# A change to a kernel

A Trainium2 kernel in raw Bass for eight cores. Each change is traced through the code before it is run; then its result is given, and at the end why.

## The inputs

From the reference program:

~~~python
D_MODEL = 1024
BATCH = 1
SEQ = 512
DEPTH = 1
MEM_LEN = 256
MLA_HEADS = 8
MLA_Q_RANK = 256
MLA_KV_RANK = 128
MLA_NOPE = 64
MLA_ROPE = 32
MLA_V = 64
ROPE_THETA = 10000.0
SB_HEADS = 8
SB_HEAD_DIM = 64
X_HEADS = 4
X_HEAD_DIM = 128
D_FF = -(-8 * D_MODEL // (3 * 256)) * 256
Q_BLOCK = 128
EPS = 1e-6
SB_WIDTH = SB_HEADS * SB_HEAD_DIM
IN_SPLITS = (MLA_Q_RANK, MLA_KV_RANK, MLA_ROPE, SB_WIDTH, SB_WIDTH, SB_WIDTH, D_MODEL, D_MODEL)
D_IN = MLA_Q_RANK + MLA_KV_RANK + MLA_ROPE + 3 * SB_WIDTH + 2 * D_MODEL
kernel_name = "hybrid_mla_stickbreaking_gated_block"
_drawn_inputs = setup_inputs
def setup_inputs(seed: int = 0) -> dict:
    key = jax.random.key(seed)
    ks = jax.random.split(key, 24)
    def w(k, shape, fan_in):
        return jax.random.normal(k, shape, jnp.float32) * (fan_in ** -0.5)
    def gain(k, shape):
        return 1.0 + 0.01 * jax.random.normal(k, shape, jnp.float32)
    L = DEPTH
    return {
        "x": jax.random.normal(ks[0], (BATCH, SEQ, D_MODEL), jnp.float32),
        "mem": jax.random.normal(ks[1], (BATCH, MEM_LEN, D_MODEL), jnp.float32),
        "positions": jnp.broadcast_to(jnp.arange(SEQ, dtype=jnp.int32)[None, :], (BATCH, SEQ)),
        "g_mix": gain(ks[2], (L, D_MODEL)),
        "w_in": w(ks[3], (L, D_MODEL, D_IN), D_MODEL),
        "b_gate": 0.01 * jax.random.normal(ks[4], (L, 2, D_MODEL), jnp.float32),
        "g_q_lat": gain(ks[5], (L, MLA_Q_RANK)),
        "w_uq": w(ks[6], (L, MLA_Q_RANK, MLA_HEADS * (MLA_NOPE + MLA_ROPE)), MLA_Q_RANK),
        "g_kv_lat": gain(ks[7], (L, MLA_KV_RANK)),
        "w_ukv": w(ks[8], (L, MLA_KV_RANK, MLA_HEADS * (MLA_NOPE + MLA_V)), MLA_KV_RANK),
        "w_a_proj": w(ks[9], (L, MLA_HEADS * MLA_V, D_MODEL), MLA_HEADS * MLA_V),
        "w_b_proj": w(ks[10], (L, SB_WIDTH, D_MODEL), SB_WIDTH),
        "w_o": w(ks[11], (L, D_MODEL, D_MODEL), D_MODEL),
        "g_x": gain(ks[12], (L, D_MODEL)),
        "g_mem": gain(ks[13], (L, D_MODEL)),
        "w_xq": w(ks[14], (L, D_MODEL, X_HEADS * X_HEAD_DIM), D_MODEL),
        "w_xkv": w(ks[15], (L, D_MODEL, 2 * X_HEADS * X_HEAD_DIM), D_MODEL),
        "w_xo": w(ks[16], (L, X_HEADS * X_HEAD_DIM, D_MODEL), X_HEADS * X_HEAD_DIM),
        "g_ffn": gain(ks[17], (L, D_MODEL)),
        "w_gate": w(ks[18], (L, D_MODEL, D_FF), D_MODEL),
        "w_up": w(ks[19], (L, D_MODEL, D_FF), D_MODEL),
        "w_down": w(ks[20], (L, D_FF, D_MODEL), D_FF),
        "g_final": gain(ks[21], (D_MODEL,)),
    }
def setup_inputs(seed=0):
    import zlib
    import numpy as np
    out = dict(_drawn_inputs(seed))
    spreads = {}
    factors = {'g_mix': 8.0,
     'b_gate': 8.0,
     'g_q_lat': 8.0,
     'g_kv_lat': 8.0,
     'g_x': 8.0,
     'g_mem': 8.0,
     'g_ffn': 8.0,
     'g_final': 5.482}
    for name, (base, spread) in spreads.items():
        noise = np.random.default_rng([zlib.crc32(name.encode()), seed]).standard_normal(out[name].shape)
        drawn = base * np.exp(spread * noise) if base else spread * noise
        out[name] = __import__('jax').numpy.asarray(drawn.astype(out[name].dtype))
    for name, factor in factors.items():
        out[name] = (out[name] * factor).astype(out[name].dtype)
    return out
~~~

## The kernel

This version passes the check below. Parts that the changes do not touch are left out, as marked.

~~~python
from contextlib import ExitStack
import concourse.bass as bass
import numpy as np
from concourse import mybir
from concourse.alu_op_type import AluOpType as ALU
F32 = mybir.dt.float32
F32R = mybir.dt.float32r
I32 = mybir.dt.int32
ACT = mybir.ActivationFunctionType
AX_X = mybir.AxisListType.X
CORES = 8
P = 128
S = 512
OWN = S // CORES
D = 1024
KD = D // P
NT = S // P
MEM = 256
NH, NOPE, ROPE, DV = 8, 64, 32, 64
QK = NOPE + ROPE
QR, KVR = 256, 128
# ... lines 22 to 29 left out
MLA_SCALE = QK ** -0.5
# ... lines 31 to 34 left out
KB = 1024
C_CQ, C_CKV, C_SBQ = 0, QR, QR + KVR + ROPE
C_SBK, C_SBV = C_SBQ + 512, C_SBQ + 1024
C_G = C_SBV + 512
VC = (KVR + ROPE + 512) // 2
VREST = VC - KVR - ROPE
# ... lines 41 to 62 stand in the diff
SLOT += [CYCLE[n % len(CYCLE)] for n in range(U_END - len(SLOT))]
TURN = [SLOT[:u + 1].count(SLOT[u]) for u in range(U_END)]
def build(nc, x, xo, mem, small, ukv, stream, out):
    with ExitStack() as ctx:
        arena0 = 16512
        at = [arena0]
        def sb_at(name, shape, dt, off):
            size = int(np.prod(shape[1:])) * 4
            assert off + size <= 229344, (name, off, size)
            return nc.alloc_sbuf_tensor_at(name, shape, dt, offset=off)
        def sb(name, shape, dt=F32):
            off = at[0]
            at[0] += (int(np.prod(shape[1:])) * 4 + 31) // 32 * 32
            return sb_at(name, shape, dt, off)
        def region(size):
            off = at[0]
# ... lines 79 to 89 left out
        eps_c, half_pi_c, one_c = consts[:, 0:1], consts[:, 1:2], consts[:, 2:3]
        rs_own, rs_q, rs_x, rs_xs, rs_f = (sb(n, [P, 1]) for n in ("rs_own", "rs_q", "rs_x", "rs_xs", "rs_f"))
# ... lines 92 to 104 left out
        h_own = sb("h_own", [P, KD, OWN])
# ... lines 106 to 108 left out
        sig = sb("sig", [P, 16, OWN])
# ... lines 110 to 115 left out
        dve_row = [sb(f"dve_row{n}", [P, S]) for n in range(3)]
# ... lines 117 to 119 left out
        c0 = at[0]
        mask_mla = sb("mask_mla", [P, S])
        c_raw = sb("c_raw", [P, NT, KVR + ROPE])
        kr_tmp, kr_one, kr = sb("kr_tmp", [P, NT, ROPE]), sb("kr_one", [P, NT, ROPE]), sb("kr", [P, NT, PAIRS, ROPE])
        cn_t, kr_t, q_abs = (sb(n, [P, S]) for n in ("cn_t", "kr_t", "q_abs"))
        q_rope = sb("q_rope", [P, 2, OWN])
        q_diag = sb("q_diag", [P, PAIRS, P])
        at[0] = max(at[0], c0 + 16 * KB)
        mask_sb = sb("mask_sb", [P, NT, OWN])
        cn = sb("cn", [P, NT, KVR])
        sbq_diag = sb("sbq_diag", [P, PAIRS, P])
        w_kv = sb("w_kv", [P, 1024])
        c1 = at[0]
        a0 = region(32 * KB)
        x_t, h_lo = sb_at("x_t", [P, KD, S], F32, a0), sb_at("h_lo", [P, KD, S], F32R, a0)
        h_hi = sb_at("h_hi", [P, KD, S], F32R, a0 + 16 * KB)
        probs, p_t, stick, sp = (sb_at(n, [P, NT, S], F32, a0 + 8 * KB * i) for i, n in enumerate(("probs", "p_t", "stick", "sp")))
        sp_after = [sb_at(f"sp_after{n}", [P, S], F32, a0 + 8 * KB + 2 * KB * n) for n in range(2)]
        sp_lo = sb_at("sp_lo", [P, NT, S], F32R, a0 + 24 * KB)
        after_lo = [sb_at(f"after_lo{n}", [P, S], F32R, a0 + 8 * KB + 2 * KB * n) for n in range(2)]
        o_lat = sb_at("o_lat", [P, S], F32, a0 + 12 * KB)
        xk, xv = sb_at("xk", [P, XH, MEM], F32, a0), sb_at("xv", [P, 2, S], F32, a0 + 4 * KB)
        b0 = region(16 * KB)
# ... lines 143 to 149 stand in the diff
        mem_t, mem_lo = sb_at("mem_t", [P, KD, MEM], F32, at[0]), sb("mem_lo", [P, KD, MEM], F32R)
        rs_mem = sb("rs_mem", [P, MEM])
        xq_t = sb_at("xq_t", [P, XH, OWN], F32, at[0])
        mem_sq = sb("mem_sq", [P, MEM])
        xout_t = sb_at("xout_t", [P, XH, OWN], F32, at[0])
        mem_sum = sb("mem_sum", [P, MEM])
        w_raw, w_lo = [], []
        for s in range(RING):
            off = region(8 * KB)
            w_raw.append(sb_at(f"w_raw{s}", [P, 2048], F32, off))
            w_lo.append(sb_at(f"w_lo{s}", [P, 2048], F32R, off))
        assert c1 - c0 >= 24 * KB
        spare = [slot_x, slot_m, slot_h, c0, c0 + 8 * KB, c0 + 16 * KB, b0, a0 + 8 * KB, a0 + 16 * KB, a0 + 24 * KB, b0 + 8 * KB]
# ... lines 163 to 165 left out
        ps = [ctx.enter_context(nc.psum_tensor(f"ps{b}", [P, S], F32)) for b in range(8)]
# ... lines 167 to 173 left out
        unit_done, stat_mm, rs_ok = sem("unit_done"), sem("stat_mm"), sem("rs_ok")
# ... lines 175 to 181 left out
        kt_mm, cn_t_ok, kr_t_ok, sbk_mm, sbk_ok, q_abs_mm, q_abs_ok = map(
            sem, ("kt_mm", "cn_t_ok", "kr_t_ok", "sbk_mm", "sbk_ok", "q_abs_mm", "q_abs_ok"))
        sbq_row_ok, sbq_mm, sbq_ok = map(sem, ("sbq_row_ok", "sbq_mm", "sbq_ok"))
        s_mm, s_min_ok, e_ok, p_ok, p_t_mm, pt_act_ok, pt_dve_ok = map(
            sem, ("s_mm", "s_min_ok", "e_ok", "p_ok", "p_t_mm", "pt_act_ok", "pt_dve_ok"))
        o_lat_mm, o_lat_ok, uv_mm, oa_ok = map(sem, ("o_lat_mm", "o_lat_ok", "uv_mm", "oa_ok"))
        g_row_ok, g_mm, g_bias_ok, g_exp_ok, sig_ok = map(sem, ("g_row_ok", "g_mm", "g_bias_ok", "g_exp_ok", "sig_ok"))
        z_mm, z_ok, l_ok, sp_ok, sums_ok, w_mm, a_ok, pvb_mm, ob_ok = map(
            sem, ("z_mm", "z_ok", "l_ok", "sp_ok", "sums_ok", "w_mm", "a_ok", "pvb_mm", "ob_ok"))
        mem_stat, mn_ok, mem_hi_ok, mem_lo_ok, xv_ok, xk_ok = map(sem, ("mem_stat", "mn_ok", "mem_hi_ok", "mem_lo_ok", "xv_ok", "xk_ok"))
# ... lines 192 to 200 left out
        def fl(ap):
            return ap.bitcast(F32)
# ... lines 203 to 214 left out
        class Steps:
            def __init__(self, eng, s):
                self.eng, self.sem, self.n = eng, s, 0
            def link(self, ins):
                ins.then_inc(self.sem, 1)
                self.n += 1
                self.eng.wait_ge(self.sem, self.n)
        def arrived(eng, u):
            eng.wait_ge(raw_in[SLOT[u]], 16 * TURN[u])
# ... lines 224 to 227 left out
        def _(sp_q):
            def unit(u):
                if SLOT[u] in SLOT[:u]:
                    sp_q.wait_ge(unit_done, max(v for v in range(u) if SLOT[v] == SLOT[u]) + 1)
                elif SLOT[u] >= S_MORE:
                    sp_q.wait_ge(pvb_mm, 2)
                elif SLOT[u] >= S_EARLY:
                    sp_q.wait_ge(uv_mm, 1)
                    sp_q.wait_ge(z_ok, NT)
# ... lines 237 to 243 stand in the diff
                        part = stream[OFFS[u] + i * P * c // 2:OFFS[u] + (i + 1) * P * c // 2]
                        sp_q.dma_start(w_raw[SLOT[u]][:, i * c // 2:(i + 1) * c // 2], part.rearrange("(p c) -> p c", p=P)).then_inc(done, 16)
                    return
                sp_q.dma_start(w_raw[SLOT[u]][:, 0:c], stream[OFFS[u]:OFFS[u + 1]].rearrange("(p c) -> p c", p=P)).then_inc(raw_in[SLOT[u]], 16)
            def x_chunk(c):
                k0, k1 = X_CHUNKS[c]
                sp_q.dma_start(x_t[:, k0:k1, :], x[P * k0 * S:P * k1 * S].rearrange("(p k n) -> p k n", p=P, n=S)).then_inc(x_in[c], 16)
            def va_piece(s, p):
                k0, k1 = V_PIECES[s][p]
                done = va_in[s][p] if p < len(va_in[s]) else raw_in[s]
                sp_q.dma_start(w_raw[s][:, k0 * VC:k1 * VC],
# ... lines 255 to 261 left out
            sp_q.dma_start(xo_t[:, :, :], xo).then_inc(xo_in, 16)
            for u in range(2, U_END):
                unit(u)
                if u == SPLIT[2]:
                    sp_q.dma_start(par[:, R_QROW:R_END], small[:, R_QROW:R_END]).then_inc(rows_in, 16)
                if u == U_SBQ:
                    sp_q.dma_start(w_kv[:, :], ukv).then_inc(ukv_in, 16)
                    sp_q.dma_start(mem_t[:, :, :], mem).then_inc(mem_in, 16)
            for i in range(2):
                f = slice(4 * i, 4 * i + 4)
                sp_q.wait_ge(y_ok, i + 1)
                sp_q.dma_start(out[:, f, :], y_t[:, f, :]).then_inc(y_out, 16)
            sp_q.wait_ge(y_out, 32)
        @block.tensor
        def _(pe):
# ... lines 277 to 280 left out
            def by_depth(u, acts, bank, n, k_first=0, kts=4, start=True, stop=True):
# ... lines 282 to 287 left out
                last.then_inc(unit_done, 1)
# ... lines 289 to 291 left out
            def by_columns(u, acts, bank, k_first, start, stop, n=S):
                arrived(pe, u)
                w = w_raw[SLOT[u]]
                kts = 2048 // (2 * n)
                for kk in range(kts):
                    for i in range(2):
                        c = (2 * kk + i) * n
                        last = pe.matmul(ps[bank][i * OWN:(i + 1) * OWN, 0:n], acts[:, k_first + kk, :], w[:, c:c + n],
                                         start=start and kk == 0, stop=stop and kk == kts - 1)
                last.then_inc(unit_done, 1)
# ... lines 302 to 310 left out
            def two_units(u, acts, ready, banks, k_first, start, between):
# ... lines 312 to 315 left out
                quarter(u, acts, banks[1], k_first, 1, start, False).then_inc(unit_done, 1)
                between()
                quarter(u + 1, acts, banks[1], k_first + 2, 1, False, True).then_inc(unit_done, 1)
# ... lines 319 to 329 left out
            def flip(bank, row, n):
                for k in range(n):
                    last = pe.transpose(ps[bank][:, tok(k)], row[:, tok(k)], ident[:, :])
                return last
# ... lines 334 to 367 left out
            flip(7, act_row[0], 2).then_inc(cq_mm, 1)
# ... lines 369 to 372 left out
            pe.wait_ge(g_row_ok, 1)
            flip(7, dve_row[2], 4).then_inc(g_mm, 1)
# ... lines 375 to 377 left out
            def mem_keys(s, bank, first=0, steps=2 * KD):
                u = SPLIT[s]
                pe.wait_ge(lo_ok, split_count(s))
                for n in range(first, first + steps):
                    h, k = n // KD, n % KD
                    c = slice((h * KD + k) * P, (h * KD + k + 1) * P)
                    last = three(ps[bank][:, h * MEM:(h + 1) * MEM], w_hi[HI_SLOT[s]][:, c], w_lo[SLOT[u]][:, c],
                                 mem_hi[:, k, :], mem_lo[:, k, :], k == 0, k == KD - 1)
                if first + steps == 2 * KD:
                    last.then_inc(unit_done, 1)
            def mem_values(s, bank, first=0, steps=2 * KD):
                u = SPLIT[s]
                pe.wait_ge(lo_ok, split_count(s))
                for n in range(first, first + steps):
                    t, k = n // KD, n % KD
                    c = slice(k * 256, (k + 1) * 256)
                    last = three(ps[bank][:, t * 256:(t + 1) * 256], mem_hi[:, k, tok(t)], mem_lo[:, k, tok(t)],
                                 w_hi[HI_SLOT[s]][:, c], w_lo[SLOT[u]][:, c], k == 0, k == KD - 1)
                if first + steps == 2 * KD:
                    last.then_inc(unit_done, 1)
# ... lines 398 to 406 left out
            last.then_inc(unit_done, 1)
            pe.wait_ge(cn_ok, NT)
# ... lines 409 to 417 left out
            def sb_keys(u, s, m, bank):
                pe.wait_ge(lo_ok, split_count(s))
                for k in range(KD):
                    c = slice((m * KD + k) * P, (m * KD + k + 1) * P)
                    last = three(ps[bank][:, :], w_hi[HI_SLOT[s]][:, c], w_lo[SLOT[u]][:, c], h_hi[:, k, :], h_lo[:, k, :],
                                 k == 0, k == KD - 1)
                last.then_inc(unit_done if m else sbk_mm, 1)
# ... lines 425 to 427 left out
            pe.wait_ge(g_bias_ok, 1)
            flip(7, act_row[1], 4).then_inc(nope_mm, 1)
            pe.wait_ge(rope_row_ok, 1)
            flip(6, dve_row[0], 2).then_inc(rope_mm, 1)
            pe.wait_ge(sbv_b_ok, 4)
            sb_keys(U_SBK, 4, 1, 3)
# ... lines 434 to 436 left out
            pe.wait_ge(q_diag_ok, 2)
            pe.wait_ge(ukv_in, 16)
            for i in range(PAIRS):
                last = pe.matmul(ps[5][:, tok(i)], w_kv[:, tok(i)], q_diag[:, i, :], start=True, stop=True)
# ... lines 441 to 449 stand in the diff
            for i in range(PAIRS):
                if i >= 2:
                    pe.wait_ge(sbk_ok, i - 1)
                pe.matmul(ps[i][:, :], q_abs[:, tok(i)], cn_t[:, :], start=True, stop=False)
# ... lines 454 to 487 stand in the diff
            def add_product(t, w, hi, lo):
                pe.matmul(ps[t][:, :], w[:, :], hi, start=False, stop=True, skip_group_check=True)
                return pe.matmul(ps[t][:, :], w[:, :], lo, start=False, stop=True, skip_group_check=True)
            pe.wait_ge(tri_ok, 2)
            for n, t in enumerate((3, 2, 1, 0)):
# ... lines 493 to 496 left out
                if n >= 2:
                    pe.wait_ge(after_lo_ok, n - 1)
                    last = add_product(t, ones_r, after_hi[n - 2][:, :], after_lo[n - 2][:, :])
# ... lines 500 to 507 left out
            def values_product(n, t, pairs):
                for i in pairs:
                    bank = 6 if i < 2 else 3
# ... lines 511 to 531 left out
            for j in range(2):
                for part in range(2):
                    last = quarter(U_WO + j, m_t, 2 + part, 2 * j, part, j == 0, False)
                last.then_inc(unit_done, 1)
# ... lines 536 to 545 left out
            flip(6, act_row[1], 2).then_inc(xq_mm, 1)
# ... lines 547 to 568 left out
            def turn(b):
# ... lines 570 to 572 left out
                flip(3 + b % 2, act_row[b % 2], FN[b] // P).then_inc(f_mm, 1)
# ... lines 574 to 610 left out
            last.then_inc(unit_done, 1)
# ... lines 612 to 615 left out
        def _(act):
            steps = Steps(act, act_step)
            def inv_rms(dst, src, size):
                steps.link(act.activation(dst, src, ACT.Ln, scale=1.0 / size, bias=eps_c[0:dst.shape[0], :]))
                act.activation(dst, dst, ACT.Exp, scale=-0.5).then_inc(rs_ok, 1)
# ... lines 621 to 623 left out
            def split_hi(s, pieces=1, piece=0):
                u = SPLIT[s]
                if s < 2 and piece < V_PIECES[s][-1][0]:
                    act.wait_ge(va_in[s][[k0 <= piece < k1 for k0, k1 in V_PIECES[s]].index(True)], 16)
                else:
                    arrived(act, u)
                if HI_SLOT[s] in HI_SLOT[:s]:
                    act.wait_ge(unit_done, max(SPLIT[n] for n in range(s) if HI_SLOT[n] == HI_SLOT[s]) + 1)
                c = UNITS[u][1] // pieces
                part = slice(piece * c, (piece + 1) * c)
                act.activation(w_hi[HI_SLOT[s]][:, part], w_raw[SLOT[u]][:, part], ACT.Copy).then_inc(hi_ok, 1)
# ... lines 635 to 637 left out
            act.activation(tri_r[:, :], neg_tri[:, :], ACT.Copy).then_inc(tri_ok, 1)
            act.activation(ones_r[:, :], neg_ones[:, :], ACT.Copy).then_inc(tri_ok, 1)
            act.wait_ge(small_in, 16)
            for k in range(KD):
                act.wait_ge(x_in[X_CHUNK[k]], 16)
                act.activation(h_hi[:, k, :], x_t[:, k, :], ACT.Copy, scale=par[:, R_MIX + k:R_MIX + k + 1]).then_inc(h_hi_ok, 1)
# ... lines 644 to 652 left out
            act.wait_ge(unit_done, 2)
            for t in range(NT):
                act.wait_ge(c_raw_ok, t + 1)
                act.activation(sbv[:, t, 0:VREST], ps[t][:, KVR + ROPE:VC], ACT.Copy, scale=rs_tok[:, t:t + 1]).then_inc(sbv_a_ok, 1)
            act.wait_ge(stat_mm, 2)
            inv_rms(rs_own[:, :], ps[6][:, 0:1], D)
            act.wait_ge(unit_done, U_CQ + 1)
            act.activation(act_row[0][:, 0:QR], ps[5][:, 0:QR], ACT.Copy, scale=rs_own[:, :]).then_inc(cq_row_ok, 1)
# ... lines 661 to 666 left out
            act.activation(cos_t[:, :, :], turns[:, :, :], ACT.Sin, bias=half_pi_c).then_inc(trig_ok, 1)
# ... lines 668 to 672 left out
            def rest_out(t):
                act.activation(sbv[:, t, VREST:S], ps[t][:, 0:VC], ACT.Copy, scale=rs_tok[:, t:t + 1]).then_inc(sbv_b_ok, 1)
            act.wait_ge(unit_done, SPLIT[3] + 1)
# ... lines 676 to 678 left out
            act.wait_ge(unit_done, U_UQ + 1)
            act.activation(act_row[1][:, :], ps[5][:, :], ACT.Copy, scale=rs_q[:, :]).then_inc(qn_row_ok, 1)
            rest_out(2)
            rest_out(3)
            split_hi(5)
            act.wait_ge(kt_mm, 1)
            act.activation(cn_t[:, :], ps[0][:, :], ACT.Copy).then_inc(cn_t_ok, 1)
            act.wait_ge(sbk_mm, 1)
            act.activation(sbk[:, 0, :], ps[2][:, :], ACT.Copy).then_inc(sbk_ok, 1)
            act.wait_ge(unit_done, U_SBK + 1)
            act.activation(sbk[:, 1, :], ps[3][:, :], ACT.Copy).then_inc(sbk_ok, 1)
            act.wait_ge(q_abs_mm, 1)
            act.wait_ge(mem_stat, 1)
            act.activation(q_abs[:, :], ps[5][:, :], ACT.Copy).then_inc(q_abs_ok, 1)
            inv_rms(rs_mem[:, :], ps[1][:, 0:MEM], D)
# ... lines 694 to 700 stand in the diff
                act.activation(xk[:, 2 * n:2 * n + 2, :], ps[bank][:, :].rearrange("p (h n) -> p h n", h=2), ACT.Copy).then_inc(xk_ok, 1)
            def values_out(u, n, bank):
                act.wait_ge(unit_done, u + 1)
                act.activation(xv[:, :, 256 * n:256 * (n + 1)], ps[bank][:, :].rearrange("p (t n) -> p t n", t=2), ACT.Copy).then_inc(xv_ok, 1)
            act.wait_ge(mn_ok, 1)
            act.activation(mem_hi[:, :, :], mem_t[:, :, :], ACT.Copy).then_inc(mem_hi_ok, 1)
            for i in range(PAIRS):
# ... lines 708 to 722 stand in the diff
            def sums_hi(n):
                act.wait_ge(sums_ok, n + 1)
                act.activation(after_hi[n][:, :], sp_after[n][:, :], ACT.Copy).then_inc(after_hi_ok, 1)
            for n, t in enumerate((3, 2, 1, 0)):
                act.wait_ge(z_ok, n + 1)
                steps.link(act.activation(stick[:, t, :], ps[t][:, :], ACT.Abs))
                steps.link(act.activation(stick[:, t, :], stick[:, t, :], ACT.Exp, scale=-1.0))
# ... lines 730 to 735 stand in the diff
            def row_out(i, bank):
                act.activation(act_row[0][:, i * 256:(i + 1) * 256], ps[bank][:, 0:256], ACT.Copy).then_inc(row_ok, 1)
            def rows_out(left, u, banks):
                act.wait_ge(left_mm, left)
                row_out(0, banks[0])
                act.wait_ge(unit_done, u + 1)
                row_out(1, banks[1])
            for n, t in enumerate((3, 2, 1, 0)):
                act.wait_ge(w_mm, n + 1)
                act.activation(stick[:, t, :], ps[t][:, :], ACT.Exp).then_inc(a_ok, 1)
                if n == 1:
                    act.wait_ge(unit_done, U_A + 2)
                    for i in range(2):
                        c = slice(i * 256, (i + 1) * 256)
                        act.activation(act_row[0][:, c], ps[4][:, c], ACT.Copy).then_inc(row_ok, 1)
# ... lines 751 to 762 left out
            act.wait_ge(unit_done, U_XQ + 2)
            act.activation(act_row[1][:, 0:256], ps[4][:, 0:256], ACT.Copy).then_inc(xq_row_ok, 1)
# ... lines 765 to 767 left out
            for h in range(2):
                act.activation(xp[:, h, :], ps[2][:, h * MEM:(h + 1) * MEM], ACT.Exp,
                               bias=stat_x[:, 4 + h:5 + h], scale=rs_xs[:, :], accum_out=stat_x[:, 8 + h:9 + h]).then_inc(xe_ok, 1)
            act.wait_ge(xt_mm, 1)
            act.activation(xp_t[:, :, :], ps[0][:, :].rearrange("p (k n) -> p k n", k=4), ACT.Copy).then_inc(xp_t_ok, 1)
# ... lines 773 to 777 left out
            def hidden_exp(b):
# ... lines 779 to 782 left out
                act.activation(f_e[b % 2][:, 0:n, :], gate_up(b)[:, :, 0, :], ACT.Exp, scale=-1.0).then_inc(f_exp_ok, 1)
            for b in range(NFB):
                if b:
                    hidden_exp(b - 1)
                act.wait_ge(unit_done, min(U_F + 4 * b + 4, U_DN))
                act.activation(act_row[b % 2][:, 0:FN[b]], ps[b % 2][:, 0:FN[b]], ACT.Copy, scale=rs_f[:, :]).then_inc(f_row_ok, 1)
            hidden_exp(NFB - 1)
            for i in range(2):
                act.wait_ge(unit_done, U_END - 1 + i)
# ... lines 792 to 796 left out
        def _(pool):
# ... lines 798 to 810 left out
            pool.wait_ge(cn_ok, NT)
            pool.wait_ge(small_in, 16)
            pool.wait_ge(rows_in, 16)
            pool.tensor_scalar(mask_mla[:, :], par[:, R_KROW:R_KROW + S], par[:, R_QI:R_QI + 1], NEG, ALU.is_gt, ALU.mult).then_inc(masks_ok, 1)
            for t in range(NT):
                pool.tensor_scalar(mask_sb[:, t, :], par[:, R_QROW:R_QROW + OWN], par[:, R_KI + t:R_KI + t + 1], NEG, ALU.is_le, ALU.mult).then_inc(masks_ok, 1)
# ... lines 817 to 825 left out
        def _(dve):
            steps = Steps(dve, dve_step)
            def split_lo(s, pieces=1, piece=0):
                u = SPLIT[s]
                c = UNITS[u][1] // pieces
                part = slice(piece * c, (piece + 1) * c)
                dve.wait_ge(hi_ok, split_count(s, piece))
                dve.tensor_tensor(w_lo[SLOT[u]][:, part], w_raw[SLOT[u]][:, part], fl(w_hi[HI_SLOT[s]][:, part]), ALU.subtract).then_inc(lo_ok, 1)
# ... lines 834 to 839 left out
            for k in range(KD):
# ... lines 841 to 843 left out
                dve.scalar_tensor_tensor(out=h_lo[:, k, :], in0=x_t[:, k, :], scalar=par[:, R_MIX + k:R_MIX + k + 1],
                                         in1=fl(h_hi[:, k, :]), op0=ALU.mult, op1=ALU.subtract).then_inc(h_ok, 1)
# ... lines 846 to 850 left out
            dve.tensor_tensor(h_own[:, :, :], xo_t[:, :, :], gain(R_MIX, KD), ALU.mult).then_inc(h_own_ok, 1)
# ... lines 852 to 856 left out
            dve.wait_ge(unit_done, 2)
            for t in range(NT):
                dve.tensor_scalar(c_raw[:, t, :], ps[t][:, 0:KVR + ROPE], rs_tok[:, t:t + 1], None, ALU.mult).then_inc(c_raw_ok, 1)
# ... lines 860 to 864 left out
            steps.link(dve.tensor_copy(pos_f[:, :], par[:, R_POS:R_POS + NT + 1].bitcast(I32)))
            steps.link(dve.tensor_tensor(a, par[:, R_FREQ:R_FREQ + ROPE].unsqueeze(1).to_broadcast([P, NT + 1, ROPE]),
                                         pos_f[:, :].unsqueeze(2).to_broadcast([P, NT + 1, ROPE]), ALU.mult))
            for unit in (4096.0, 1.0):
                steps.link(dve.tensor_scalar(tn, a, 1.0 / (2 * np.pi * unit), magic, ALU.mult, ALU.add))
                steps.link(dve.tensor_scalar(tn, tn, magic, unit, ALU.subtract, ALU.mult))
                for c in (c1, c2, c3):
                    steps.link(dve.scalar_tensor_tensor(out=a, in0=tn, scalar=-c, in1=a, op0=ALU.mult, op1=ALU.add))
# ... lines 873 to 881 stand in the diff
            dve.wait_ge(rs_ok, 2)
            split_lo(3)
            dve.wait_ge(cq_mm, 1)
            dve.reduce_sum(cq_sum[:, :, :], halves_of(7, 2), AX_X).then_inc(cq_sum_ok, 1)
            dve.wait_ge(cq_sum_ok, 1)
            dve.tensor_tensor(cq_t[:, :, :], cq_sum[:, :, :], gain(R_Q, 2), ALU.mult).then_inc(cq_t_ok, 1)
            def rope(out, tmp, src, trig):
                h = ROPE // 2
                dve.tensor_tensor(tmp(0, h), src(h, ROPE), trig(sin_t, 0, h), ALU.mult)
                dve.tensor_tensor(tmp(h, ROPE), src(0, h), trig(sin_t, h, ROPE), ALU.mult)
                steps.link(dve.tensor_tensor(out, src(0, ROPE), trig(cos_t, 0, ROPE), ALU.mult))
                return dve.tensor_tensor(out, out, tmp(0, ROPE), ALU.add)
            dve.wait_ge(trig_ok, 2)
            dve.wait_ge(c_raw_ok, NT)
            rope(kr_one[:, :, :], lambda i, j: kr_tmp[:, :, i:j], lambda i, j: c_raw[:, :, KVR + i:KVR + j],
                 lambda tr, i, j: tr[:, 0:NT, i:j]).then_inc(kr_ok, 1)
            dve.wait_ge(kr_ok, 1)
            dve.tensor_copy(kr[:, :, :, :], kr_one[:, :, :].unsqueeze(2).to_broadcast([P, NT, PAIRS, ROPE])).then_inc(kr_ok, 1)
            dve.wait_ge(rs_ok, 3)
# ... lines 901 to 907 stand in the diff
            dve.wait_ge(unit_done, U_UQ + 1)
            steps.link(dve.tensor_scalar(dve_row[2][:, 0:NH * ROPE], ps[6][:, 0:NH * ROPE], rs_q[:, :], None, ALU.mult))
            heads = [t[:, 0:NH * ROPE].rearrange("p (h d) -> p h d", h=NH) for t in (dve_row[0], rope_tmp, dve_row[2])]
            rope(heads[0], lambda i, j: heads[1][:, :, i:j], lambda i, j: heads[2][:, :, i:j],
                 lambda tr, i, j: tr[:, NT:NT + 1, i:j].to_broadcast([P, NH, j - i])).then_inc(rope_row_ok, 1)
            dve.tensor_scalar(dve_row[1][:, :], ps[4][:, :], rs_own[:, :], None, ALU.mult).then_inc(sbq_row_ok, 1)
            def diagonal(dst, bank, done):
                for half in range(2):
                    r = slice(half * OWN, (half + 1) * OWN)
                    dve.reduce_sum(dst[r, :, r], halves_of(bank, PAIRS, r), AX_X).then_inc(done, 1)
            dve.tensor_scalar(rs_z[:, :], rs_tok[:, :], SB_SCALE, None, ALU.mult).then_inc(rs_z_ok, 1)
            dve.wait_ge(kt_mm, 2)
            dve.tensor_copy(kr_t[:, :], ps[1][:, :]).then_inc(kr_t_ok, 1)
            split_lo(5)
# ... lines 922 to 925 left out
            dve.reduce_sum(q_rope[:, :, :], halves_of(6, 2), AX_X).then_inc(q_rope_ok, 1)
            dve.wait_ge(sbq_mm, 1)
            diagonal(sbq_diag, 7, sbq_ok)
            dve.wait_ge(rs_ok, 5)
            for k in range(KD):
# ... lines 931 to 941 stand in the diff
            dve.wait_ge(e_ok, PAIRS)
# ... lines 943 to 957 stand in the diff
                z = ps[t][:, :].rearrange("p (h n) -> p h n", h=NH)
                dve.scalar_tensor_tensor(out=z, in0=z, scalar=rs_z[:, t:t + 1],
                                         in1=mask_sb[:, t:t + 1, :].to_broadcast([P, NH, OWN]), op0=ALU.mult, op1=ALU.add).then_inc(z_ok, 1)
            def softplus(n):
                t = 3 - n
                dve.wait_ge(l_ok, n + 1)
                dve.scalar_tensor_tensor(out=sp[:, t, :], in0=ps[t][:, :], scalar=0.0, in1=stick[:, t, :],
                                         op0=ALU.max, op1=ALU.add).then_inc(sp_ok, 1)
                if n in (1, 2):
                    dve.wait_ge(sp_ok, n + 1)
                    if n == 2:
                        dve.wait_ge(sums_ok, 1)
                    earlier = sp[:, 3, :] if n == 1 else sp_after[0][:, :]
                    dve.tensor_tensor(sp_after[n - 1][:, :], sp[:, t, :], earlier, ALU.add).then_inc(sums_ok, 1)
            def soft_lo(n):
                t = 3 - n
                dve.wait_ge(sp_hi_ok, n + 1)
                if n < 3:
                    dve.wait_ge(sums_ok, max(n, 1))
                dve.tensor_tensor(sp_lo[:, t, :], sp[:, t, :], fl(sp_hi[t][:, :]), ALU.subtract).then_inc(sp_lo_ok, 1)
            def sums_lo(n):
                dve.wait_ge(after_hi_ok, n + 1)
# ... lines 980 to 993 stand in the diff
            sums_lo(1)
            soft_lo(3)
            dve.wait_ge(unit_done, U_XV + 1)
            dve.tensor_copy(xv[:, :, 0:256], ps[7][:, :].rearrange("p (t n) -> p t n", t=2)).then_inc(xv_ok, 1)
            def halves(n):
# ... lines 999 to 1004 stand in the diff
                dve.wait_ge(pvb_mm, g + 1)
                for half in range(2):
                    r = slice(half * OWN, (half + 1) * OWN)
                    dve.tensor_copy(ob_t[r, 2 * g:2 * g + 2, :],
                                    ps[bank][r, 0:2 * P].rearrange("p (i n) -> p i n", i=2)[:, :, r]).then_inc(ob_ok, 1)
            split_lo(8)
            dve.wait_ge(m_a_ok, 2)
            for i, f in halves(2):
                steps.link(dve.tensor_tensor(m_t[:, f, :], cut((7, 6)[i], 4), sig[:, KD + 4 * i:KD + 4 * i + 4, :], ALU.mult))
                dve.tensor_tensor(m_t[:, f, :], m_t[:, f, :], m_a[:, f, :], ALU.add).then_inc(m_ok, 1)
            split_lo(9)
            def residual(n, new, old, banks, added, h, row, done=None):
                for i, f in halves(n):
                    dve.tensor_tensor(new[:, f, :], cut(banks[i], 4), old[:, f, :], ALU.add).then_inc(added, 1)
                    dve.wait_ge(added, i + 1)
                    ins = dve.tensor_tensor(h[:, f, :], new[:, f, :], gain(row + 4 * i, 4), ALU.mult)
# ... lines 1021 to 1032 left out
            dve.tensor_scalar(stat_x[:, 4:6], stat_x[:, 0:2], rs_xs[:, :], -1.0, ALU.mult, ALU.mult).then_inc(xmax_ok, 1)
            dve.wait_ge(xe_ok, 2)
            steps.link(dve.reciprocal(stat_x[:, 12:14], stat_x[:, 8:10]))
            for h in range(2):
                dve.tensor_scalar(xp[:, h, :], xp[:, h, :], stat_x[:, 12 + h:13 + h], None, ALU.mult).then_inc(xp_ok, 1)
            for g, bank in enumerate((1, 4)):
                dve.wait_ge(xpv_mm, g + 1)
                dve.tensor_copy(xout_t[:, 2 * g:2 * g + 2, :], cut(bank, 2)).then_inc(xout_ok, 1)
# ... lines 1041 to 1043 left out
            for b in range(NFB):
# ... lines 1045 to 1050 left out
                dve.tensor_tensor(f_t[:, 4 * b:4 * b + n, :], gate_up(b)[:, :, 1, :], s, ALU.mult).then_inc(f_ok, 1)
            steps.link(residual(5, x4_t, x3_t, (7, 2), x4_ok, y_t, R_FINAL))
            dve.wait_ge(rs_ok, 8)
            for i in range(2):
                f = slice(4 * i, 4 * i + 4)
                dve.tensor_tensor(y_t[:, f, :], y_t[:, f, :], rs_end[:, :].unsqueeze(1).to_broadcast([P, 4, OWN]), ALU.mult).then_inc(y_ok, 1)
def kernel(x, mem, positions, g_mix, w_in, b_gate, g_q_lat, w_uq, g_kv_lat, w_ukv, w_a_proj, w_b_proj, w_o, g_x, g_mem,
# ... lines 1058 to 1063 left out
    w_in, w_uq, w_ukv, w_xkv = (_np.asarray(w)[0] for w in (w_in, w_uq, w_ukv, w_xkv))
# ... lines 1065 to 1068 left out
    def by_k(w, per):
        r = rows(w)
        return [r[:, k:k + per, :].reshape(P, -1) for k in range(0, r.shape[1], per)]
    def by_tile(w):
        r = rows(w).reshape(P, KD, -1, P).transpose(0, 2, 1, 3)
        return [r[:, m:m + 2].reshape(P, -1) for m in range(0, r.shape[1], 2)]
    def blocks(w, n=S):
        return [w[:, c:c + n] for c in range(0, w.shape[1], n)]
    def by_sides(w):
        tiles = blocks(w, P)
        return by_k(cat(tiles[0::2] + tiles[1::2], 1), 2048 // w.shape[1])
    v_cols = cat([w_in[:, C_CKV:C_SBQ], w_in[:, C_SBV:C_G]], 1)
    uq = w_uq.reshape(QR, NH, QK)
# ... lines 1082 to 1090 stand in the diff
    assert [u.shape[1] for u in units] == [c for _, c in UNITS]
    pieces = [units[s][:, k0 * VC:k1 * VC] for s in range(2) for k0, k1 in V_PIECES[s]]
    stream = cat([u.reshape(-1) for u in pieces + units[2:-1] + [units[-1][:, :1024], units[-1][:, 1024:]]])
    kv = w_ukv.reshape(KVR, NH, NOPE + DV)
    uk = kv[:, :, :NOPE].reshape(KVR, PAIRS, 2 * NOPE).transpose(2, 1, 0).reshape(P, S)
    ukv = _np.ascontiguousarray(cat([uk, kv[:, :, NOPE:].reshape(KVR, S)], 1))
# ... lines 1097 to 1121 left out
~~~

## The check

Each version is built for the chip and then run in the instruction-level simulator with its race detector on. The run must end, and the outputs must be finite and agree with the reference within bounds. A version can fail by a data race, a semaphore race, a deadlock, NaN or inf, wrong values, a read of memory that it has not written, or a refusal by the build. The simulator fills memory that was never written with NaN and refuses most reads of bytes that still belong to an earlier tile.

## Change 1, to the kernel above

~~~diff
--- before.py
+++ after.py
@@ -41,22 +41,22 @@
 R_MIX, R_X, R_MEM, R_FFN, R_FINAL, R_BIAS, R_Q = 0, 8, 16, 24, 32, 40, 56
 R_FREQ, R_QI, R_KI, R_POS, R_QROW, R_KROW, R_KV, R_END = 58, 90, 91, 95, 100, 164, 676, 804
 UNITS = ([("va", 4 * VC)] * 2 + [("cq", KD * QR)] + [("vb", 4 * VC)] + [("gate", 2048)] * 4 + [("vb", 4 * VC)]
-         + [("sbq", 2048)] * 2 + [("uq", 2 * NH * QK)] + [("sbk", 2048)] * 2 + [("gate", 2048)] * 4 + [("xk", 2048), ("xv", 2048)]
+         + [("sbq", 2048)] * 2 + [("uq", 2 * NH * QK)] + [("sbk", 2048)] + [("gate", 2048)] * 4 + [("sbk", 2048), ("xk", 2048), ("xv", 2048)]
          + [("a", 2048)] * 2 + [("b", 2048)] * 2 + [("xk", 2048)] + [("wo", 2048)] * 4 + [("xq", 2048)] * 2 + [("xv", 2048)]
          + [("xo", 2048)] * 2 + [("ffn", 2048)] * 22 + [("down", 2048)] * 11)
-(U_CQ, U_SBQ, U_UQ, U_SBK, U_XK, U_XV, U_A, U_B, U_XK2, U_WO, U_XQ, U_XV2, U_XO, U_F, U_DN, U_END) = (
-    2, 9, 11, 12, 18, 19, 20, 22, 24, 25, 29, 31, 32, 34, 56, 67)
-U_G = (4, 5, 6, 7, 14, 15, 16, 17)
+(U_CQ, U_SBQ, U_UQ, U_SBK, U_SBK2, U_XK, U_XV, U_A, U_B, U_XK2, U_WO, U_XQ, U_XV2, U_XO, U_F, U_DN, U_END) = (
+    2, 9, 11, 12, 17, 18, 19, 20, 22, 24, 25, 29, 31, 32, 34, 56, 67)
+U_G = (4, 5, 6, 7, 13, 14, 15, 16)
 OFFS = [0]
 for _name, _cols in UNITS:
     OFFS.append(OFFS[-1] + P * _cols)
-SPLIT = (0, 1, 3, 8, 12, 13, U_XK, U_XV, U_XK2, U_XV2)
+SPLIT = (0, 1, 3, 8, U_SBK, U_SBK2, U_XK, U_XV, U_XK2, U_XV2)
 PIECES = 4
 WARM, FILL = 16, 6
 X_CHUNKS = ((0, 1), (1, 2), (2, 3), (3, 4), (4, 6), (6, 8))
 X_CHUNK = [c for c, (k0, k1) in enumerate(X_CHUNKS) for _ in range(k0, k1)]
 V_PIECES = (((0, 1), (1, 2), (2, 3), (3, 4)), ((0, 2), (2, 4)))
-HI_SLOT = [n % 2 if SPLIT[n] < U_XK else 0 for n in range(len(SPLIT))]
+HI_SLOT = [0, 1, 0, 1, 0, 1, 0, 2, 0, 0]
 RING, S_X, S_M, S_H, S_SCORES, S_EARLY, S_MORE, SLOTS = 7, 7, 8, 9, 10, 12, 14, 18
 CYCLE = [4, 5, 6, 10, 11, 0, 12, 13, 1, 2, 3, 14, 15, 16, 17]
 SLOT = [u % S_H for u in range(U_XK)] + list(range(S_M)) + [S_H, 10, 11, 0, 12, 13, 1, 2, 3, 14, 15, 16, 17]
@@ -143,7 +143,7 @@
         x_sq = sb_at("x_sq", [P, KD, S], F32, b0)
         sbk, sbv = sb_at("sbk", [P, PAIRS, S], F32, b0), sb_at("sbv", [P, NT, S], F32, b0 + 8 * KB)
         h0 = region(16 * KB)
-        w_hi = [sb_at(f"w_hi{s}", [P, 2048], F32R, h0 + 8 * KB * s) for s in range(2)]
+        w_hi = [sb_at(f"w_hi{s}", [P, 2048], F32R, off) for s, off in enumerate((h0, h0 + 8 * KB, a0 + 16 * KB))]
         mem_hi = sb_at("mem_hi", [P, KD, MEM], F32R, h0 + 8 * KB)
         f_t = sb_at("f_t", [P, FF // P, OWN], F32, h0 + 8 * KB)
         f_s = [sb_at(f"f_s{n}", [P, 4, OWN], F32, h0 + 14 * KB + KB * n) for n in range(2)]
@@ -237,7 +237,7 @@
                 elif SLOT[u] >= S_SCORES:
                     sp_q.wait_ge(s_min_ok, PAIRS)
                 elif SLOT[u] == S_H:
-                    sp_q.wait_ge(unit_done, U_G[-1] + 1)
+                    sp_q.wait_ge(unit_done, U_SBK2 + 1)
                 c = UNITS[u][1]
                 if u == U_END - 1:
                     for i, done in enumerate((last_in, raw_in[SLOT[u]])):
@@ -441,9 +441,15 @@
             last.then_inc(q_abs_mm, 1)
             pe.wait_ge(sbq_row_ok, 1)
             flip(7, dve_row[1], 4).then_inc(sbq_mm, 1)
+            pe.wait_ge(cn_t_ok, 1)
+            for j in range(4):
+                by_columns(U_G[4 + j], h_own, 0, 2 * j, j == 0, j == 3)
             pe.wait_ge(q_rope_ok, 1)
-            sb_keys(U_SBK + 1, 5, 0, 4)
-            sb_keys(U_SBK + 1, 5, 1, 6)
+            sb_keys(U_SBK2, 5, 0, 4)
+            pe.wait_ge(sbq_ok, 2)
+            pe.wait_ge(g_row_ok, 2)
+            flip(7, dve_row[2], 4).then_inc(g_mm, 1)
+            sb_keys(U_SBK2, 5, 1, 6)
             pe.wait_ge(q_abs_ok, 1)
             pe.wait_ge(cn_t_ok, 1)
             pe.wait_ge(rs_ok, 5)
@@ -454,34 +460,31 @@
             for i in range(PAIRS):
                 r = slice(i * ROPE, (i + 1) * ROPE)
                 pe.matmul(ps[i][:, :], q_rope[r, :, :], kr_t[r, :], start=False, stop=True).then_inc(s_mm, 1)
-            for j in range(4):
-                by_columns(U_G[4 + j], h_own, 5, 2 * j, j == 0, j == 3)
+            pe.wait_ge(mem_lo_ok, 1)
+            mem_keys(6, 5)
             pe.wait_ge(p_ok, PAIRS)
             for t in range(NT):
                 for i in range(PAIRS):
                     last = pe.transpose(ps[t][:, tok(i)], probs[:, i, tok(t)], ident[:, :])
                 last.then_inc(p_t_mm, 1)
-            pe.wait_ge(sbq_ok, 2)
-            pe.wait_ge(g_row_ok, 2)
-            flip(7, dve_row[2], 4).then_inc(g_mm, 1)
-            pe.wait_ge(mem_lo_ok, 1)
-            mem_keys(6, 5)
+            pe.wait_ge(g_bias_ok, 2)
+            mem_values(7, 7, 0, 9)
             pe.wait_ge(pt_act_ok, 2)
             pe.wait_ge(pt_dve_ok, 2)
             pe.wait_ge(sbk_ok, 4)
-            for t in range(NT):
-                last = pe.matmul(ps[6][:, :], cn[:, t, :], p_t[:, t, :], start=t == 0, stop=t == NT - 1)
-            last.then_inc(o_lat_mm, 1)
             for t in (3, 2, 1, 0):
                 for i in range(PAIRS):
                     last = pe.matmul(ps[t][:, tok(i)], sbk[:, i, tok(t)], sbq_diag[:, i, :], start=i == 0, stop=True, skip_group_check=True)
                 last.then_inc(z_mm, 1)
+            for t in range(NT):
+                last = pe.matmul(ps[6][:, :], cn[:, t, :], p_t[:, t, :], start=t == 0, stop=t == NT - 1)
+            last.then_inc(o_lat_mm, 1)
+            mem_values(7, 7, 9, 4)
             pe.wait_ge(o_lat_ok, 1)
             for i in range(PAIRS):
                 last = pe.matmul(ps[6][:, tok(i)], w_kv[:, S + i * P:S + (i + 1) * P], o_lat[:, tok(i)], start=True, stop=True)
             last.then_inc(uv_mm, 1)
-            pe.wait_ge(g_bias_ok, 2)
-            mem_values(7, 7)
+            mem_values(7, 7, 13, 3)
             pe.wait_ge(oa_ok, 2)
             by_columns(U_A, oa_t, 4, 0, True, False)
             by_columns(U_A + 1, oa_t, 4, 2, False, True)
@@ -694,7 +697,7 @@
             split_hi(6)
             act.wait_ge(sbk_mm, 2)
             act.activation(sbk[:, 2, :], ps[4][:, :], ACT.Copy).then_inc(sbk_ok, 1)
-            act.wait_ge(unit_done, U_SBK + 2)
+            act.wait_ge(unit_done, U_SBK2 + 1)
             act.activation(sbk[:, 3, :], ps[6][:, :], ACT.Copy).then_inc(sbk_ok, 1)
             def keys_out(u, n, bank):
                 act.wait_ge(unit_done, u + 1)
@@ -708,15 +711,15 @@
                 act.wait_ge(s_min_ok, i + 1)
                 act.activation(probs[:, i, :], probs[:, i, :], ACT.Exp, bias=stat[:, i:i + 1], scale=-1.0,
                                accum_out=stat[:, 4 + i:5 + i]).then_inc(e_ok, 1)
+            split_hi(7)
+            act.wait_ge(g_bias_ok, 2)
+            steps.link(act.activation(sig[:, :, :], sig[:, :, :], ACT.Exp, scale=-1.0))
+            steps.link(act.activation(sig[:, :, :], sig[:, :, :], ACT.Ln, bias=one_c))
+            act.activation(sig[:, :, :], sig[:, :, :], ACT.Exp, scale=-1.0).then_inc(sig_ok, 1)
             for t in range(2):
                 act.wait_ge(p_t_mm, t + 1)
                 act.activation(p_t[:, t, :], ps[t][:, :], ACT.Copy).then_inc(pt_act_ok, 1)
-            act.wait_ge(g_bias_ok, 2)
-            act.activation(sig[:, :, :], sig[:, :, :], ACT.Exp, scale=-1.0).then_inc(g_exp_ok, 1)
             keys_out(U_XK, 0, 5)
-            split_hi(7)
-            act.wait_ge(o_lat_mm, 1)
-            act.activation(o_lat[:, :], ps[6][:, :], ACT.Copy).then_inc(o_lat_ok, 1)
             def soft_hi(n):
                 act.wait_ge(sp_ok, n + 1)
                 act.activation(sp_hi[3 - n][:, :], sp[:, 3 - n, :], ACT.Copy).then_inc(sp_hi_ok, 1)
@@ -730,6 +733,9 @@
                 act.activation(stick[:, t, :], stick[:, t, :], ACT.Ln, bias=one_c).then_inc(l_ok, 1)
                 if n >= 1:
                     soft_hi(n - 1)
+                if n == 2:
+                    act.wait_ge(o_lat_mm, 1)
+                    act.activation(o_lat[:, :], ps[6][:, :], ACT.Copy).then_inc(o_lat_ok, 1)
             sums_hi(0)
             sums_hi(1)
             soft_hi(3)
@@ -873,9 +879,9 @@
             pi32 = 3.1415925
             steps.link(dve.tensor_scalar(a, a, pi32, -pi32, ALU.min, ALU.max))
             dve.scalar_tensor_tensor(out=tn, in0=a, scalar=-1.0, in1=a, op0=ALU.mult, op1=ALU.min).then_inc(trig_arg, 1)
-            def gate_row(g):
+            def gate_row(g, bank):
                 dve.wait_ge(unit_done, U_G[4 * g + 3] + 1)
-                dve.tensor_scalar(dve_row[2][:, :], ps[4 + g][:, :], rs_own[:, :], None, ALU.mult).then_inc(g_row_ok, 1)
+                dve.tensor_scalar(dve_row[2][:, :], ps[bank][:, :], rs_own[:, :], None, ALU.mult).then_inc(g_row_ok, 1)
             def gate_bias(g):
                 dve.wait_ge(g_mm, g + 1)
                 dve.tensor_tensor(sig[:, KD * g:KD * (g + 1), :], cut(7, KD), gain(R_BIAS + KD * g, KD), ALU.add).then_inc(g_bias_ok, 1)
@@ -901,7 +907,7 @@
             for t in range(NT):
                 dve.scalar_tensor_tensor(out=cn[:, t, :], in0=c_raw[:, t, 0:KVR], scalar=rs_c[:, t:t + 1],
                                          in1=par[:, R_KV:R_KV + KVR], op0=ALU.mult, op1=ALU.mult).then_inc(cn_ok, 1)
-            gate_row(0)
+            gate_row(0, 4)
             gate_bias(0)
             split_lo(4)
             dve.wait_ge(rs_ok, 4)
@@ -931,11 +937,14 @@
                 last = dve.scalar_tensor_tensor(out=mem_t[:, k, :], in0=mem_t[:, k, :], scalar=par[:, R_MEM + k:R_MEM + k + 1],
                                                 in1=rs_mem[:, :], op0=ALU.mult, op1=ALU.mult)
             last.then_inc(mn_ok, 1)
+            gate_row(1, 0)
             split_lo(6)
-            dve.wait_ge(mem_hi_ok, 1)
-            dve.tensor_tensor(mem_lo[:, :, :], mem_t[:, :, :], fl(mem_hi[:, :, :]), ALU.subtract).then_inc(mem_lo_ok, 1)
+            gate_bias(1)
             dve.wait_ge(masks_ok, NT + 1)
             for i in range(PAIRS):
+                if i == 2:
+                    dve.wait_ge(mem_hi_ok, 1)
+                    dve.tensor_tensor(mem_lo[:, :, :], mem_t[:, :, :], fl(mem_hi[:, :, :]), ALU.subtract).then_inc(mem_lo_ok, 1)
                 dve.wait_ge(s_mm, i + 1)
                 dve.tensor_tensor_reduce(out=probs[:, i, :], in0=ps[i][:, :], in1=mask_mla[:, :], scale=-MLA_SCALE, scalar=3.0e38,
                                          op0=ALU.add, op1=ALU.min, accum_out=stat[:, i:i + 1]).then_inc(s_min_ok, 1)
@@ -943,15 +952,10 @@
             steps.link(dve.reciprocal(stat[:, 8:12], stat[:, 4:8]))
             for i in range(PAIRS):
                 dve.tensor_scalar(probs[:, i, :], probs[:, i, :], stat[:, 8 + i:9 + i], None, ALU.mult).then_inc(p_ok, 1)
-            gate_row(1)
+            split_lo(7)
             for t in range(2, NT):
                 dve.wait_ge(p_t_mm, t + 1)
                 dve.tensor_copy(p_t[:, t, :], ps[t][:, :]).then_inc(pt_dve_ok, 1)
-            gate_bias(1)
-            dve.wait_ge(g_exp_ok, 1)
-            steps.link(dve.tensor_scalar(sig[:, :, :], sig[:, :, :], 1.0, None, ALU.add))
-            steps.link(dve.reciprocal(sig[:, :, :], sig[:, :, :]))
-            split_lo(7)
             dve.wait_ge(rs_z_ok, 1)
             for n, t in enumerate((3, 2, 1, 0)):
                 dve.wait_ge(z_mm, n + 1)
@@ -980,14 +984,14 @@
                 dve.wait_ge(sums_ok, 2)
                 dve.tensor_tensor(after_lo[n][:, :], sp_after[n][:, :], fl(after_hi[n][:, :]), ALU.subtract).then_inc(after_lo_ok, 1)
             softplus(0)
+            softplus(1)
+            soft_lo(0)
+            softplus(2)
+            soft_lo(1)
             dve.wait_ge(uv_mm, 1)
             for half in range(2):
                 r = slice(half * OWN, (half + 1) * OWN)
                 dve.tensor_copy(oa_t[r, :, :], ps[6][r, :].rearrange("p (i n) -> p i n", i=PAIRS)[:, :, r]).then_inc(oa_ok, 1)
-            softplus(1)
-            soft_lo(0)
-            softplus(2)
-            soft_lo(1)
             softplus(3)
             soft_lo(2)
             sums_lo(0)
@@ -999,6 +1003,7 @@
                 for i in range(2):
                     dve.wait_ge(comb_mm, 2 * n + i - 1)
                     yield i, slice(4 * i, 4 * i + 4)
+            dve.wait_ge(sig_ok, 1)
             for i, f in halves(1):
                 dve.tensor_tensor(m_a[:, f, :], cut((7, 5)[i], 4), sig[:, f, :], ALU.mult).then_inc(m_a_ok, 1)
             for g, bank in enumerate((6, 3)):
@@ -1082,9 +1087,10 @@
     uq = cat([uq[:, :, :NOPE].reshape(QR, -1)] + [uq[:, i::2, NOPE:].reshape(QR, -1) for i in range(2)], 1)
     x_keys = by_tile(w_xkv[:, :XH * XD])
     x_values = [by_k(w, KD) for w in blocks(w_xkv[:, XH * XD:], 256)]
+    sb_keys = by_tile(w_in[:, C_SBK:C_SBV])
     gates, vb = by_sides(w_in[:, C_G:C_G + D]) + by_sides(w_in[:, C_G + D:]), by_k(v_cols[:, VC:], 4)
     units = (by_k(v_cols[:, :VC], 4) + by_k(w_in[:, :QR], KD) + vb[:1] + gates[:4] + vb[1:]
-             + by_k(w_in[:, C_SBQ:C_SBK], 4) + by_k(uq, 2) + by_tile(w_in[:, C_SBK:C_SBV]) + gates[4:] + x_keys[:1] + x_values[0]
+             + by_k(w_in[:, C_SBQ:C_SBK], 4) + by_k(uq, 2) + sb_keys[:1] + gates[4:] + sb_keys[1:] + x_keys[:1] + x_values[0]
              + by_sides(w_a) + by_sides(w_b) + x_keys[1:] + by_sides(w_o) + by_sides(w_xq) + x_values[1] + by_sides(w_xo)
              + [u for g, v in zip(blocks(w_gate, FB), blocks(w_up, FB)) for u in by_k(cat([g, v], 1), 1024 // g.shape[1])]
              + by_sides(w_down[:-4 * P]) + [u for w in blocks(w_down[-4 * P:]) for u in by_sides(w)])
~~~

### Trace

1. The hunks, in order.
- Units: the second "sbk" unit moves from index 13 to 17 (U_SBK2) and the late gates become 13..16. SPLIT follows. HI_SLOT becomes [0,1,0,1,0,1,0,2,0,0].
- `w_hi` gains a third tile at `a0 + 16 * KB`.
- SP: the slot 9 gate waits for `U_SBK2 + 1`.
- PE: the late gates run earlier, in bank 0. The g_mm flip moves between the two sb_keys calls. `mem_keys(6, 5)` moves before the probability transposes. `mem_values(7, 7)` is cut into 9+4+3 steps. The z products go before o_lat.
- ACT: split_hi(7) and the sigmoid move up. The o_lat copy moves into the stick loop at n == 2.
- DVE: gate_row takes a bank. mem_lo, gate_bias(1) and split_lo(7) move. The oa_t copies move after softplus(2). A `sig_ok` wait is added.
- Host: the units are reordered to match.

2. Do slots and unit counts agree? `SLOT = [u % S_H for u in range(U_XK)]` puts 12 in slot 3, 13..16 in 4..7 and 17 in 8. Slot 8 already held split unit 8, so w_lo[8] exists. PE order gives unit_done 13 (sbk), 14..17 (gates), 18 (sbk2), 19 (mem_keys) and 20 (the mem_values piece where 13+3=16). Index order holds. The slot 9 threshold is 18 both before and after. The host list `sb_keys[:1] + gates[4:] + sb_keys[1:]` matches.

3. Can the early part deadlock? split_hi(5) on ACT needs unit 17, whose slot 8 waits for unit_done 9. Units 13..16 need 5..8. All of these come before any PE wait on cn_t_ok. gate_row(1, 0) needs unit_done 17, and PE reaches that after cn_t_ok. The g_mm flip needs sbq_ok 2 and g_row_ok 2, and DVE issues both without needing sb_keys(5, 1). mem_lo needs s_mm 2, mn_ok and mem_hi_ok, all upstream of mem_keys. No cycle shows.

4. Are the PSUM moves safe? Bank 0: `pe.wait_ge(cn_t_ok, 1)` covers the ACT read. DVE's gate_row read is covered by `pe.wait_ge(g_row_ok, 2)` before the score matmul rewrites bank 0. Bank 7: sbq_ok 2 covers diagonal's read, and `pe.wait_ge(g_bias_ok, 2)` precedes mem_values. Bank 5: q_abs_ok is waited for before mem_keys. Bank 6: q_rope_ok precedes `sb_keys(U_SBK2, 5, 1, 6)`, and sbk_ok 4 precedes o_lat.

5. Which bytes does w_hi[2] occupy? It is 2048 fp32, 8 KiB, at a0+16..24 KiB. Over those bytes lie h_hi chunks 0..3 and all of `stick` (index 2 of the 8 KiB list, a0+16 KiB). For h_hi: the last printed PE readers are the sb_keys(5) calls. split_hi(7) on ACT follows s_min_ok 4, which follows s_mm and so those matmuls. That side is ordered.

6. Does `stick` get written while w_hi[2] is still needed? `stick[:, t, :]` is columns 512t..512t+511 of w_hi[2]. mem_values reads `c = slice(k * 256, (k + 1) * 256)`, so stick t holds k = 2t and 2t+1. By hand, steps 0..8 are t=0 with k=0..7, then t=1 with k=0. Steps 9..12 are t=1, k=1..4. Steps 13..15 are t=1, k=5..7. Only the first piece comes before the z products.

7. ACT trip n=0 waits `z_ok` 1 and writes stick t=3 (k=6,7). n=1 writes t=2 (k=4,5), n=2 writes t=1 (k=2,3), n=3 writes t=0 (k=0,1). z_ok comes from DVE after z_mm, which PE raises before steps 9..15. Is there any wait tying ACT to those steps? The loop holds `act.wait_ge(z_ok, n + 1)`, its own links, sp_ok through soft_hi and, after Ln at n == 2, o_lat_mm. o_lat_mm is raised before step 9, and sp_ok comes from softplus, which waits on l_ok. None waits for unit 19. So step 12's read of k=4 and ACT's n=1 write of columns 1024..1535 are unordered, as are steps 10 and 11 (k=2,3) against n=2. That is a data race.

8. Steps 13..15 are worse in value. PE waits `o_lat_ok` 1 first, and ACT gives it at n == 2 after stick t=3, 2 and 1 were rewritten. So on a chip k=5, 6 and 7 would be read as stick-breaking terms in place of w_xkv high parts, on every schedule, and xv for the second memory tile would be wrong.

9. The DVE move: softplus(1) now runs without `dve.wait_ge(uv_mm, 1)` in front of it. It writes `sp_after[0]`, a0+8..10 KiB, which is p_t[:, 0, :]. PE reads p_t in the o_lat matmuls, now after all of z_mm. softplus(1) waits on l_ok 2, and ACT raises that at n=1, before its o_lat_mm wait. sp_ok 2 and z_ok 4 do not cover o_lat either. That is a second unordered pair. softplus(2) on sp_after[1], p_t[:, 1, :], has only l_ok 3, also raised before ACT's o_lat_mm wait.

10. Other places. The o_lat bytes (a0+12 KiB, p_t tiles 2 and 3) are written after o_lat_mm, so they are ordered. split_lo(7) reads w_hi[2] on DVE before it raises any z_ok, so it precedes stick. The sigmoid on ACT is linked, and DVE waits `sig_ok` 1 before m_a.

11. Weighing: the certain faults are the clobbered w_hi[2] of step 8 and the unordered pairs of steps 7 and 9. With the race detector on, the unordered accesses to a0+16..24 KiB and a0+8..12 KiB should be met during the run, before any output is compared. The Trainium skill's overview calls unsynced concurrent access to the same memory by independent engines a real hazard. A refused read of `w_hi[2]` is the fallback. The forecast is a data race.

Verdict before the run: it fails with a data race (chance of passing: 3 in 100).

### Result

The version failed with a data race.

~~~text
RaceCondition: Single-core race (core 0)
WRITE(xk_135) without proper synchronization with prior op READ(probs_125) which is PE instruction #464, but this WRITE is only synchronized with PE instructions through #463.
Prior Instruction I-899 :  PE Matmult out=[dt.float32@ps2_set:[[512, 128], [1, 128]]] in=[dt.float32@ident_55_set:[[128, 128], [1, 128]], dt.float32@probs_125_set+256:[[2048, 128], [1, 128]]] start_tensor_calc=True stop_tensor_calc=True is_transpose=True tile_size=(128, 128) tile_position=(0, 0) 
Current Instruction I-1784 : ACT Activation wait:S[unit_done]>=19 out=[dt.float32@xk_135_set:[[1024, 128], [1, 512]]] in=[dt.float32@ps5_set:[[512, 128], [1, 512]], 0, 1, 0] func=ActivationFunctionType.Copy  update:S[xk_ok]++1
~~~

## Trying a fix

ACT instruction I-1784, waiting for unit_done 19, is keys_out(U_XK, 0, 5). It writes xk[:, 0:2, :] at a0. PE instruction #464 (I-899) transposes probs[:, 0, 256:384], tile t=2, from those bytes. Moving mem_keys(6, 5) ahead of the transposes raises unit_done 19 before them, and ACT otherwise waits only for p_t_mm 2. The repair needs p_t_mm NT before this xk write; keys_out itself also serves a later unit. Three pairs found by the trace remain. Steps 7 and 8: stick overwrites w_hi[2] under the later mem_values pieces, so all sixteen steps must precede z_mm. Step 9: sp_after overwrites p_t, so softplus(1) needs o_lat_mm. Completing mem_values there keeps the third tile and the early split.

~~~diff
--- before.py
+++ after.py
@@ -469,5 +469,5 @@
                 last.then_inc(p_t_mm, 1)
             pe.wait_ge(g_bias_ok, 2)
-            mem_values(7, 7, 0, 9)
+            mem_values(7, 7)
             pe.wait_ge(pt_act_ok, 2)
             pe.wait_ge(pt_dve_ok, 2)
@@ -480,10 +480,8 @@
                 last = pe.matmul(ps[6][:, :], cn[:, t, :], p_t[:, t, :], start=t == 0, stop=t == NT - 1)
             last.then_inc(o_lat_mm, 1)
-            mem_values(7, 7, 9, 4)
             pe.wait_ge(o_lat_ok, 1)
             for i in range(PAIRS):
                 last = pe.matmul(ps[6][:, tok(i)], w_kv[:, S + i * P:S + (i + 1) * P], o_lat[:, tok(i)], start=True, stop=True)
             last.then_inc(uv_mm, 1)
-            mem_values(7, 7, 13, 3)
             pe.wait_ge(oa_ok, 2)
             by_columns(U_A, oa_t, 4, 0, True, False)
@@ -720,4 +718,5 @@
                 act.wait_ge(p_t_mm, t + 1)
                 act.activation(p_t[:, t, :], ps[t][:, :], ACT.Copy).then_inc(pt_act_ok, 1)
+            act.wait_ge(p_t_mm, NT)
             keys_out(U_XK, 0, 5)
             def soft_hi(n):
@@ -985,4 +984,5 @@
                 dve.tensor_tensor(after_lo[n][:, :], sp_after[n][:, :], fl(after_hi[n][:, :]), ALU.subtract).then_inc(after_lo_ok, 1)
             softplus(0)
+            dve.wait_ge(o_lat_mm, 1)
             softplus(1)
             soft_lo(0)
~~~

All four transposes now precede xk, all reads of w_hi[2] precede z_mm and therefore stick, and the p_t reads precede sp_after. The new waits depend on PE work that needs nothing later from ACT or DVE, so no cycle appears. unit_done still reaches 20 once for U_XV. The remaining risk is a tile placed in left-out lines, such as sp_hi or oa_t, or a bank reuse that relied on the old order. A pass is likely. Chance of passing: 82 in 100.

The patched version passed the check.

The pass confirms the set of edits together, not any one alone; the version was not run on a chip. The patch cures the fault. It gives up the three-piece `mem_values(7, 7)` and the overlap of `softplus(1)` with the o_lat products. "must precede `z_mm`" is too strong: the reads need only precede the `stick` writes, or use other bytes. "also serves a later unit" guesses at a left-out call. "All four transposes" means those of all four tiles t, sixteen `pe.transpose` instructions.

## Why change 1 failed

A progress count raised on a compute instruction covers only work ordered before its raise: the engine's own earlier compute instructions and what they had waited for. Before the change `mem_keys(6, 5)` stood after the transposes, so `act.wait_ge(unit_done, u + 1)` also covered every read of `probs`. The rule comes from the code and the message. On a chip nothing orders this pair either; which access comes first there was not run. The version's `w_hi[2]` over `stick` would give a chip wrong values on any timing (not run).

The trace in hindsight. Right outcome, wrong cause: no step examined `xk` over `probs`. Step 1 noted that `mem_keys(6, 5)` moved before the transposes, but no step listed what unit_done 19 had covered.

Step 10 is false in "p_t tiles 2 and 3": `o_lat` is 2 KiB at a0+12 KiB, tile 2 only. Step 11 is false as a forecast of place: "a0+16..24 KiB and a0+8..12 KiB" were to be met; the reported write is at a0..a0+2 KiB.

Steps 7 to 9 recount correctly against the code, but no run shows those pairs. The patched version orders both: `mem_values(7, 7)` is complete before the z products, and `softplus(1)` waits for `o_lat_mm`.

To carry over. When a block that raises a progress semaphore is moved ahead of other work on its engine, list each waiter on that count and check which reads and writes of the bytes that the waiter touches, aliased buffers included, the count used to cover.
